# A change to a kernel

A Trainium2 kernel in raw Bass. Each change is traced through the code before it is run; then its result is given, and at the end why.

## The inputs

From the reference program:

~~~python
D_MODEL = 1024
BATCH = 1
SEQ = 512
DEPTH = 2
HEAD_DIM = 64
N_Q_HEADS = 8
N_KV_HEADS = 2
ATTN_WIDTH = N_Q_HEADS * HEAD_DIM
KV_WIDTH = N_KV_HEADS * HEAD_DIM
LRU_HEADS = 4
LRU_WIDTH = LRU_HEADS * HEAD_DIM
CONV_GROUPS = 4
CONV_WIDTH = CONV_GROUPS * HEAD_DIM
MIX_WIDTH = ATTN_WIDTH + LRU_WIDTH + CONV_WIDTH
IN_SPLITS = (ATTN_WIDTH, KV_WIDTH, KV_WIDTH, LRU_WIDTH, LRU_WIDTH, CONV_WIDTH, CONV_WIDTH, CONV_WIDTH)
IN_PROJ_WIDTH = sum(IN_SPLITS)
WINDOW = 128
BLOCK = 128
LRU_CONV_K = 4
SHORT_CONV_K = 3
LRU_C = 8.0
D_FF = ((8 * D_MODEL // 3 + 127) // 128) * 128
N_SUBLAYERS = 3
N_MOD = 3 * N_SUBLAYERS
EPS = 1e-6
NEG_INF = -1e30
GRID_W = 64
CTX_LEN = 256
N_MIXERS = 4
QBLOCK = 128
ROPE_BASE = 10000.0
LN_EPS = 1e-5
RMS_EPS = 1e-6
NEG_INF_2 = -1e30
DEEPNORM_ALPHA = (2.0 * DEPTH) ** 0.25
DEEPNORM_BETA = (8.0 * DEPTH) ** -0.25
MLA_HEADS = 16
MLA_NOPE_DIM = 64
MLA_ROPE_DIM = 32
MLA_V_DIM = 64
MLA_Q_LORA = 384
MLA_KV_LORA = 256
NA_HEADS = 16
NA_ROWS = 8
def setup_inputs(seed=0):
    out = dict(first_inputs(seed))
    for name, value in second_inputs(seed + 1).items():
        if name != "x":
            out[name + "_2"] = value
    return out
def setup_inputs(seed=0):
    import zlib
    import numpy as np
    out = dict(_drawn_inputs(seed))
    spreads = {}
    factors = {'attn_sinks': 2.971,
     'lru_gate_a_b': 8.0,
     'lru_gate_x_b': 8.0,
     'g_final': 2.831,
     'ctx_2': 5.454,
     'ada_b_2': 8.0,
     'ffn_conv_b_2': 37.583,
     'mla_q_norm_2': 8.0,
     'mla_kv_norm_2': 8.0,
     'mla_w_qb_2': 4.497,
     'na_rpb_2': 64.0}
    for name, (base, spread) in spreads.items():
        noise = np.random.default_rng([zlib.crc32(name.encode()), seed]).standard_normal(out[name].shape)
        drawn = base * np.exp(spread * noise) if base else spread * noise
        out[name] = jnp.asarray(drawn.astype(out[name].dtype))
    for name, factor in factors.items():
        out[name] = (out[name] * factor).astype(out[name].dtype)
    return out
~~~

## The kernel

This version passes the check below. Parts that the changes do not touch are left out, as marked.

~~~python
import numpy as np
import concourse.bass as bass
from concourse import mybir
F32 = mybir.dt.float32
F32R = mybir.dt.float32r
ACT = mybir.ActivationFunctionType
ALU = mybir.AluOpType
AX_X = mybir.AxisListType.X
ds = bass.ds
P = 128
D = 1024
S = 512
C = 256
KD = D // P
DEPTH = 2
FF = 2816
FC = FF // P
# ... lines 18 to 25 left out
NQ, HD = 8, 64
EPS_RMS, EPS_LN = 1e-6, 1e-5
ALPHA = (2.0 * DEPTH) ** 0.25
NEG = -1e30
# ... lines 30 to 32 left out
PER = 4
LQ, LKV, NOPE, ROPE = 384, 256, 64, 32
DQ = NOPE + ROPE
GRID, NA_ROWS, NA_COLS, QC, KC_ = 64, 8, 16, 16, 32
ROWS = S // GRID
WIDE = QC + KC_
BAND = [min(max(j * QC - NA_COLS // 2, 0), GRID - KC_) for j in range(GRID // QC)]
class Counts:
    def __init__(self):
        self.at = {}
# ... lines 43 to 49 left out
        self.eng, self.sem, self.n = eng, sem, 0
    def step(self, ins):
        ins.then_inc(self.sem, 1)
        self.n = self.n + 1
        return self.n
    def wait(self, value):
        self.eng.wait_ge(self.sem, value)
    def link(self, ins):
        self.wait(self.step(ins))
# ... lines 59 to 101 left out
    wp = weight_panels(w)
    return dict(kind="gu", iters=n // 2, shapes=[(KD, 2 * P)] * 2, n=n, wait_h=norm_first, gemv=gemv, conv=conv, k0=k0, N=N, ctx=ctx,
                dma=lambda i, j: [(None, wp[:, :, ds((j if conv is None else 1 - j) * FF + k0 * P + (i * 2 if j else i) * (P if j else 2 * P), 2 * P)])],
                totals=dict(g_read=n // 2, product=n // 2, hid_hi=n // 2, hid_lo=n // 2,
                            g_affine=n // 2 if conv is not None else 0, g_conv=n // 2 if conv is not None else 0,
                            u_affine=n // 2 if conv is not None else 0))
SUMS = {None: {}, "ln": {}, "square": dict(squared=KD, square_summed=1), "mean": dict(mean_summed=1)}
# ... lines 109 to 112 left out
    return dict(squared=KD - n, pre_summed=1)
def dn_step(w, half, gate, gemv, N=S, ctx=False, sums=None):
    k0, nk = HALVES[half]
    wp = weight_panels(w)
    return dict(kind="dn", iters=KD // 2, shapes=[(nk, P)] * 2, nk=nk, gate=gate, gemv=gemv, N=N, ctx=ctx, sums=sums,
                dma=lambda i, j: [(None, wp[:, k0:k0 + nk, ds(j * P + i * (2 * P), P)])],
                totals=dict(down0=KD // 2, down1=KD // 2, **(squares_before_tail(1) if sums == "square" else SUMS[sums])))
def proj_step(dma, gate, gemvs=(), ctx_gate=None, sums=None, order=tuple(range(KD))):
    return dict(kind="proj", iters=2, shapes=[(KD, 2 * P)] * 2, gate=gate, gemvs=list(gemvs), ctx_gate=ctx_gate, sums=sums, order=order, N=S, ctx=False,
                dma=dma, totals=dict(proj0=2, proj1=2, **(squares_before_tail(2) if sums == "square" else SUMS[sums])))
# ... lines 123 to 162 left out
    wp = weight_panels(a["mla_w_in_2"][0])
# ... lines 164 to 168 left out
    return dict(kind="mla_in", iters=1, shapes=[(KD, hi - lo) for lo, hi in spans] + [(KD, P)],
                dma=dma,
                totals=dict(low_out=4, low_sq=5, low_sum=2, low_dev=2, low_full=5, low_hi=5, low_lo=5,
                            pe_rot=1, pe_key=1, rope_in=48))
# ... lines 173 to 183 left out
    return dict(kind="mla", iters=n, shapes=[(3, PER * DQ), (2, PER * P)], dma=dma,
                totals=dict(fill_made=11 * n, fill_out=11 * n, q_rot=n,
                            s_made=pairs * n, s_max=units * n, s_exp=units * n, s_shared=units * n,
                            turned0=units * n, turned1=units * n, copied0=units * n, copied1=units * n,
                            s_weighted=pairs * n, s_kept=PER * n))
# ... lines 189 to 199 left out
    return dict(kind="na", iters=1, shapes=[(KD, 2 * P)] * len(NA_PANELS), dma=dma,
                totals=dict(fill_made=na_made(32), fill_out=33, bias_in0=PER // 2 * n * 16 * ROWS, bias_in1=PER // 2 * n * 16 * ROWS,
                            bias_made=2 * NA_ALL, na_mask=16, band_in=n * 16 * 4 * ROWS, s_biased=NA_ALL,
                            s_made=NA_ALL, s_max=NA_ALL, s_exp=NA_ALL, turned0=NA_ALL, turned1=NA_ALL,
                            copied0=NA_ALL, copied1=NA_ALL, s_weighted=NA_ALL, s_shared=NA_ALL, s_kept=KD, h_hi=KD, h_ready=KD))
# ... lines 205 to 228 left out
        tot.update(deviation=1)
    if mode == "ln_x":
        tot.update(centred=KD)
# ... lines 232 to 236 left out
        tot.update(x_new=KD)
    if mode in ("rms_h", "mod_h") or then:
        tot.update(h_full=KD, h_hi=KD, h_ready=KD)
    return dict(kind="norm", mode=mode, A=A, B=B, N=N, ctx=ctx, dst=dst, then=then, fused=fused, totals=tot)
# ... lines 241 to 244 left out
        tot.update(half_used=1, half_added=1, squared=2 * n, square_summed=2)
    if g is not None:
        tot.update(x_new=KD)
    return dict(kind="rms", then=then, tail=tail, mods=mods, g=g, totals=tot)
# ... lines 249 to 252 left out
        tot.update(ctx_used=1)
    return dict(kind="ln", tail=tail, A=A, B=B, then=then, totals=tot)
def end_step(tail, A, B):
    return dict(kind="end", tail=tail, A=A, B=B,
                totals=dict(half_used=1, half_added=1, mean_summed=2, centred=2 * KD, squared=2 * KD, square_summed=2, deviation=2, r_made=2, r_spread=2,
                            x_scaled=2 * KD, x_new=2 * KD, o_tr=4, o_out=4))
def mods_step(need, lo, hi, plus=(), half=()):
    return dict(kind="mods", need=need, spans=[(lo, hi, lo)] if isinstance(lo, int) else lo, plus=plus, half=half, totals={})
def plan_block1(a, col):
# ... lines 262 to 264 left out
    for l in range(DEPTH):
# ... lines 266 to 269 left out
        before = steps[-1] if l else None
# ... lines 271 to 274 left out
        if l == 0:
            steps += [dict(kind="context", totals=dict(hc_tr=KD, hc_in=KD))]
        steps += [
                  gu_step(w_gu[0], 1, False, free[2]),
# ... lines 279 to 285 stand in the diff
                  dn_step(w_dn[1], 0, m(8), free[1]),
                  gu_step(w_gu[1], 1, False, free[2]),
                  ]
        if l == DEPTH - 1:
# ... lines 290 to 309 stand in the diff
    wp = weight_panels(w)
    heads = w[0:512, :].rearrange("(g i d) n -> d g i n", g=2, d=HD)
    def dma(i, j):
        c = ds(j * 2 * P + i * (4 * P), 2 * P)
        return [(("k", 4, 8, 0, P), wp[:, 4:8, c]),
                (("k", 0, 4, 0, HD), heads[:, 0, :, c]),
                (("k", 0, 4, HD, P), heads[:, 1, :, c])]
    return dma
def build(nc, a, out):
    rows = vector_rows(a)
    col, at = {}, 0
# ... lines 321 to 329 left out
    for st in PLAN:
# ... lines 331 to 344 left out
    for st, following in zip(streams, streams[1:] + [None]):
        st["following"] = following
    for before, st in zip(PLAN, PLAN[1:]):
        st["pre"] = before if before["kind"] in ("rms", "ln") else None
    totals = Counts()
    for st in PLAN:
# ... lines 351 to 355 left out
    def sb(name, shape, dt=F32, at=None):
        size = 4 * int(np.prod(shape[1:]))
        off = place[0] if at is None else at
        if at is None:
            place[0] += -(-size // 32) * 32
        assert base + off + size <= nc.sbuf_usable_end, (name, base + off + size, nc.sbuf_usable_end)
        return nc.alloc_sbuf_tensor_at(name, shape, dt, offset=base + off)
# ... lines 363 to 366 left out
    h_hi = sb("h_hi", [P, KD * S], F32R)
    h_lo = sb("h_lo", [P, KD * S], F32R)
    raw = sb("raw", [P, 2, 2048])
    w_hi = sb("w_hi", [P, 2, 2048], F32R)
    w_lo = sb("w_lo", [P, 2, 2048], F32R)
    g_raw_at = place[0]
# ... lines 373 to 377 left out
    tmp = place[0]
# ... lines 379 to 387 left out
    ident = sb("ident", [P, P])
# ... lines 389 to 397 left out
    mq = sb("mq", [P, 4, S], at=hid)
    mk = sb("mk", [P, S], at=hid + 8192)
    mv = sb("mv", [P, 4, P], at=hid + 10240)
    lx = sb("lx", [P, 2, S], at=hid + 12288)
    lg = sb("lg", [P, 2, S], at=hid + 16384)
    sbt = sb("sbt", [P, 2, S], at=hid + 20480)
    sct = sb("sct", [P, 2, S], at=hid + 24576)
    sxt = sb("sxt", [P, 2, S], at=hid + 28672)
    alibi = sb("alibi", [P, NQ, 2 * P], at=hid + 32768)
# ... lines 407 to 413 stand in the diff
    lt = sb("lt", [P, 2, S], at=tmp + 12288)
    gate_w = sb("gate_w", [P, 2, 2, P], at=spare + 8192)
    small = sb("small", [P, 256], at=spare + 10240)
    sinks = small[:, 0:NQ]
    lsp = small[:, 16:16 + 4 * 2]
    sm = lambda k, n=4: small[:, 32 + 4 * k:32 + 4 * k + n]
# ... lines 420 to 465 left out
    ps_all = nc.alloc_psum_tensor("ps_all", [P, 8, S], F32)
    ps_g, ps_u, ps_d = ps_all[:, 0:2, :], ps_all[:, 2:4, :], ps_all[:, 4:6, :]
# ... lines 468 to 471 left out
    ln_stats = ps_all[:, 5, :], ps_all[:, 7, :]
    ps_mod, ps_s = ps_all[:, 6, :], ps_all[:, 7, :]
    names = sorted(set(totals.at) | {"raw_in0", "raw_in1", "w_split_hi", "w_split_lo", "panel_used",
                                     "gemv_in0", "gemv_in1", "gemv_done", "gemv_reduced", "rows_in", "const_in", "x_rows_in", "c_rows_in",
# ... lines 476 to 481 stand in the diff
        return slice(k * S + h * HT, k * S + (h + 1) * HT)
    def tail_name(t):
        return {"dn": "down", "proj": "proj"}[t["kind"]]
# ... lines 485 to 492 left out
    def w_view(t, slot, shape):
        nk, n = shape
        return t[:, slot, 0:nk * n].rearrange("p (k n) -> p k n", n=n)
    def ahead(st, i, j, last):
        per = len(st["shapes"])
        if j + 2 < per:
            return st, i, j + 2
        if not last:
            return st, i + 1, j + 2 - per
        f = st["following"]
        return (f, 0, j + 2 - per) if f is not None else None
# ... lines 504 to 556 left out
        for st in PLAN:
# ... lines 558 to 579 left out
                            sp.wait_ge(sem["gates_i"], b["gates_i"])
                        sp.dma_start(gate_w[q:q + HD, m, h // 2, q:q + HD], a[name][l, h]).then_inc(sem["misc_in"], 16)
# ... lines 582 to 605 left out
                    sp.wait_ge(sem["fill_out"], b["fill_out"] + (8 * i + 4 if i else 3))
# ... lines 607 to 667 left out
    def _(pool):
# ... lines 669 to 672 left out
        pool.memset(gate_w[:, :, :, :], 0.0).then_inc(sem["consts"], 1)
        pool.memset(table[:, :, :], 0.0).then_inc(sem["table_zero"], 1)
        def split_lo(target):
# ... lines 676 to 678 left out
            if in_parts(st):
                pool.wait_ge(sem["w_part_hi"], number(st, i, j) + 1 - ctx_first)
                nc.gpsimd.tensor_tensor(part_view(w_lo, st, j, 0), part_view(raw, st, j, 0), part_view(w_hi, st, j, 0).bitcast(F32), ALU.subtract).then_inc(sem["w_part_lo"], 1)
                pool.wait_ge(sem["w_split_hi"], number(st, i, j) + 1)
                nc.gpsimd.tensor_tensor(part_view(w_lo, st, j, 1), part_view(raw, st, j, 1), part_view(w_hi, st, j, 1).bitcast(F32), ALU.subtract).then_inc(sem["w_split_lo"], 1)
# ... lines 684 to 686 left out
            nc.gpsimd.tensor_tensor(v(w_lo), v(raw), v(w_hi).bitcast(F32), ALU.subtract).then_inc(sem["w_split_lo"], 1)
        def h_low(b, n, k, N, full, to):
            hi, lo = to
            pool.wait_ge(sem["h_hi"], b["h_hi"] + n + 1)
            nc.gpsimd.tensor_tensor(lo[:, k * N:(k + 1) * N], full, hi[:, k * N:(k + 1) * N].bitcast(F32),
                                    ALU.subtract).then_inc(sem["h_ready"], 1)
        split_lo((streams[0], 0, 0))
        split_lo((streams[0], 0, 1))
        for st in PLAN:
            b = st["base"]
            if st.get("inside"):
                continue
            if st["kind"] == "norm" and "h_ready" in st["totals"]:
# ... lines 700 to 712 stand in the diff
                if st["ctx"]:
                    for k in range(KD):
                        h_low(b, KD + k, k, C, o_ctx[:, k, :], (oc_hi, oc_lo))
# ... lines 716 to 721 left out
            elif st["kind"] == "na":
                pool.wait_ge(sem["na_mask"], 16)
                def made(u):
                    i, m = u // NA_N, u % NA_N
                    pair, j = m // 4, m % 4
                    if j == 0:
                        pool.wait_ge(sem[f"bias_in{pair}"], b[f"bias_in{pair}"] + (i + 1) * (2 * 16 * ROWS))
# ... lines 729 to 770 left out
        def high(n):
            h, k = n // KD, n % KD
            act.wait_ge(sem["h_full"], b["h_full"] + n + 1)
            c0 = st["then"][1] + k
            nc.scalar.activation(h_hi[:, half(k, h)], scaled[:, n % 2, :], ACT.Identity, bias=modc[:, c0:c0 + 1]).then_inc(sem["h_hi"], 1)
# ... lines 776 to 801 left out
        def high(n):
            h, k = n // KD, n % KD
            act.wait_ge(sem["h_full"], b["h_full"] + n + 1)
            nc.scalar.activation(h_hi[:, half(k, h)], scaled[:, n % 2, :], ACT.Identity, bias=lbs_col[:, k:k + 1]).then_inc(sem["h_hi"], 1)
        def keep(h):
            nc.scalar.activation(r_sb[:, h * HT:(h + 1) * HT], ln_stats[h][:, 0:HT], ACT.Copy).then_inc(sem["r_kept"], 1)
# ... lines 808 to 823 left out
    def end_act(st, b, act):
        square_of = squares.rearrange("p k n -> p (k n)")
        c_b = st["B"]
        def square(n):
# ... lines 828 to 830 left out
        def deviation(h):
            act.wait_ge(sem["square_summed"], b["square_summed"] + h + 1)
            nc.scalar.activation(dev_col[:, 2 * h:2 * h + 2], ln_stats[h][:, 0:2], ACT.Sqrt, bias=eps[:, 1:2]).then_inc(sem["deviation"], 1)
        def shifted(n):
            h, k = n // KD, n % KD
            act.wait_ge(sem["x_scaled"], b["x_scaled"] + n + 1)
            nc.scalar.activation(x[:, half(k, h)], x[:, half(k, h)], ACT.Identity, bias=colv[:, c_b + k:c_b + k + 1]).then_inc(sem["x_new"], 1)
        def rows_out(t):
            act.wait_ge(sem["o_tr"], b["o_tr"] + t + 1)
            nc.scalar.activation(x_out[:, t, :].rearrange("p (c n) -> p c n", c=2), ps_all[:, row_banks[t]:row_banks[t] + 2, :], ACT.Copy).then_inc(sem["o_out"], 1)
# ... lines 841 to 852 left out
            shifted(n)
        rows_out(2)
# ... lines 855 to 901 stand in the diff
            nm, es, su = (sm(q * 6 + t) for t in (1, 2, 3))
            nc.scalar.activation(es, nm, ACT.Exp, bias=sinks_col(h))
# ... lines 904 to 934 stand in the diff
            return nc.scalar.activation(low[:, k, 0:C], cbank[:, c * C:(c + 1) * C], ACT.Copy)
        places = [[(0, ps_g[:, 0, :], 0), (1, ps_g[:, 1, :], 1)], [(2, ps_u[:, 0, :], 0), (3, ps_u[:, 1, :], 1)], [(4, ps_g[:, 0, :], 0)]]
        def square(k0, k1):
# ... lines 938 to 941 left out
        def deviation(n):
            act.wait_ge(sem["low_sum"], b["low_sum"] + n + 1)
            pair = ((ps_g[:, 1, :], ps_s[:, 0:C]), (ps_u[:, 1, :], ps_mod[:, 0:C]))[n]
# ... lines 945 to 947 left out
        for j in range(3):
            act.wait_ge(sem["panel_used"], st["p0"] + j + 1)
# ... lines 950 to 955 left out
        act.wait_ge(sem["panel_used"], st["p0"] + 4)
        act.wait_ge(sem["rope_in"], 48)
        nc.scalar.activation(low_pe[:, C:T], ps_u[:, 0, :], ACT.Copy)
        nc.scalar.activation(low_pe[:, 0:C], ps_d[:, 1, 0:C], ACT.Copy).then_inc(sem["low_out"], 1)
# ... lines 960 to 965 left out
        nc.scalar.activation(kr[:, 0:C], low_pe[:, 0:C], ACT.Copy).then_inc(sem["act_chain"], 1)
# ... lines 967 to 981 left out
                act.wait_ge(sem["panel_used"], st["p0"] + 2 * i + 2)
# ... lines 983 to 1004 left out
            ins.then_inc(sem["fill_out"], 1)
# ... lines 1006 to 1017 left out
        def copy(u, g):
            n = u % MLA_N
            act.wait_ge(sem["turned0"], b["turned0"] + 2 * u + g + 1)
            if u >= 2:
                act.wait_ge(sem["s_weighted"], b["s_weighted"] + u - 1)
            t = 2 if MLA_PAIRS[n][1] else 6
            nc.scalar.activation(half_t(n, g, 0, t), ps_all[:, 4, 0:t * HD].rearrange("p (t q) -> p t q", q=HD), ACT.Copy).then_inc(sem["copied0"], 1)
        def keep(u):
            i, n = u // MLA_N, u % MLA_N
            hp, ctx, q = MLA_PAIRS[n]
            act.wait_ge(sem["s_weighted"], b["s_weighted"] + u + 1)
            N, to = (C, o_ctx) if ctx else (S, o_lat)
            nc.scalar.activation(to[:, 2 * i + hp, :], ps_all[:, 6, 0:N], ACT.Copy).then_inc(sem["s_kept"], 1)
# ... lines 1031 to 1058 left out
                act.wait_ge(sem["panel_used"], st["p0"] + na_panel(parts[-1]) + 1)
# ... lines 1060 to 1077 left out
            ins.then_inc(sem["fill_out"], 1)
        def exps(u):
            act.wait_ge(sem["s_max"], b["s_max"] + u + 1)
            if u >= 2:
                for h in range(2):
                    act.wait_ge(sem[f"turned{h}"], b[f"turned{h}"] + u - 1)
            for g in range(2):
                at = lambda t: stat[:, 8 * (u % 2) + 2 * t + g:8 * (u % 2) + 2 * t + g + 1]
                ins = nc.scalar.activation(prob_n[:, u % 2, g, :], ps_all[:, 2 * (u % 2) + g, :], ACT.Exp, bias=at(1), accum_out=at(2))
            ins.then_inc(sem["s_exp"], 1)
        def copy(u):
            act.wait_ge(sem["turned0"], b["turned0"] + u + 1)
            if u >= 2:
                act.wait_ge(sem["s_weighted"], b["s_weighted"] + u - 1)
            nc.scalar.activation(half_nt(u, 0), ps_all[:, 4, :].rearrange("p (u q) -> p u q", q=HD), ACT.Copy).then_inc(sem["copied0"], 1)
        def keep(u):
            act.wait_ge(sem["s_weighted"], b["s_weighted"] + u + 1)
            nc.scalar.activation(on_lat[:, u // 4, :].rearrange("p (r j q) -> p r j q", **permuted), ps_all[:, 6, :].rearrange("p (j r q) -> p r j q", **permuted),
                                 ACT.Copy).then_inc(sem["s_kept"], 1)
        def high(k):
            act.wait_ge(sem["s_kept"], b["s_kept"] + k + 1)
            nc.scalar.activation(h_hi[:, k * S:(k + 1) * S], on_lat[:, k, :], ACT.Copy).then_inc(sem["h_hi"], 1)
# ... lines 1100 to 1121 left out
    def _(act):
        ch = Chain(act, sem["act_chain"])
# ... lines 1124 to 1128 left out
                act.wait_ge(sem["panel_used"], n - 1)
# ... lines 1130 to 1134 left out
            act.wait_ge(sem["panel_used"], number(st, i, j) - 1)
# ... lines 1136 to 1146 left out
                act.wait_ge(sem["panel_used"], number(st, i, j) - 1)
# ... lines 1148 to 1154 left out
                act.wait_ge(sem["panel_used"], number(st, i, j) - 1)
# ... lines 1156 to 1171 left out
        for st in PLAN:
# ... lines 1173 to 1227 left out
                def high(i):
                    act.wait_ge(sem["product"], pr + i + 1)
                    nc.scalar.activation(hid_hi[:, ds(i * (2 * N), 2 * N)].rearrange("p (c n) -> p c n", c=2), prod_t[:, :, 0:N],
                                         ACT.Copy).then_inc(sem["hid_hi"], 1)
# ... lines 1232 to 1313 left out
            elif st["kind"] == "gather":
                act.wait_ge(sem["s_kept"], b["s_kept"])
                for k in range(KD):
                    nc.scalar.activation(h_hi[:, k * S:(k + 1) * S], (o_lat if st["ctx"] else on_lat)[:, k, :], ACT.Copy).then_inc(sem["h_hi"], 1)
                if st["ctx"]:
# ... lines 1319 to 1377 stand in the diff
                    pe.wait_ge(sem[f"at_pt{n // 2}"], b[f"at_pt{n // 2}"] + h)
                for j in range(2):
                    if n == 0 and j == 0:
                        continue
# ... lines 1382 to 1385 left out
        def values(h):
            i, g = h // 2, h % 2
            for n in range(2):
                pe.wait_ge(sem[f"at_pt{n}"], b[f"at_pt{n}"] + h + 1)
            if h >= 2 and g == 0:
                pe.wait_ge(sem["y_at"], b["y_at"] + i)
            for n in range(4):
                o = ps_s[g * HD:(g + 1) * HD, n * P:(n + 1) * P]
                for j in range(1 if n == 0 else 0, 2):
# ... lines 1395 to 1410 stand in the diff
            for k in ((0, 1, 2), (3, 4))[n]:
                pe.wait_ge(sem["low_sq"], b["low_sq"] + k + 1)
                first, last = k == 3 * n, k == 2 + 2 * n
                nc.tensor.matmul((ps_g, ps_u)[n][:, 1, :], mean_m[:, :], low_squares[n][:, k - 3 * n, C:T], start=first, stop=last)
                ins = nc.tensor.matmul((ps_s, ps_mod)[n][:, 0:C], mean_m[:, :], low_squares[n][:, k - 3 * n, 0:C], start=first, stop=last)
# ... lines 1416 to 1418 left out
        for j in range(4):
# ... lines 1420 to 1422 left out
            whi, wlo = (w_view(t, j % 2, st["shapes"][j]) for t in (w_hi, w_lo))
            if j == 0:
# ... lines 1425 to 1434 left out
                first_panel(st, [bank for bank, c0, c1, c in plans[j]]).then_inc(sem["panel_used"], 1)
# ... lines 1436 to 1906 left out
        def triple(o, whi, wlo, mhi, mlo, first, last):
            nc.tensor.matmul(o, whi, mhi, start=first, stop=False)
            nc.tensor.matmul(o, whi, mlo, start=False, stop=False)
            return nc.tensor.matmul(o, wlo, mhi, start=False, stop=last)
# ... lines 1911 to 2281 left out
    def mixer_dve(st, b, dve, ch, mix_gemv):
        l = st["l"]
        V = nc.vector
        cw = lambda name, t, c, taps: colv[:, col[name] + (l * taps + t) * 2 + c:col[name] + (l * taps + t) * 2 + c + 1]
# ... lines 2286 to 2291 left out
        V.tensor_scalar(s, z2, 1.0, None, ALU.mult).then_inc(sem["lam_in"], 1)
        dve.wait_ge(sem["lam_exp"], b["lam_exp"] + 1)
# ... lines 2294 to 2305 left out
        V.tensor_scalar(lsp[:, 4:6], s, -8.0, None, ALU.mult).then_inc(sem["lru_q"], 1)
        dve.wait_ge(sem["in_evac"], b["in_evac"] + 1)
        for c in range(2):
            ch.link(V.tensor_scalar(cx[:, c, :], lx[:, c, :], cw("lconv_w", 3, c, 4), cb("lconv_b", c), ALU.mult, ALU.add))
            for t in (1, 2, 3):
                o = cx[:, c, t:]
                ins = V.scalar_tensor_tensor(o, lx[:, c, 0:S - t], cw("lconv_w", 3 - t, c, 4), o, ALU.mult, ALU.add)
                if t < 3:
# ... lines 2314 to 2390 stand in the diff
        V = nc.vector
        for half, (ready, t_, ps, off) in enumerate((("g_affine", gate_t, ps_g, FC), ("u_affine", prod_t, ps_u, 0))):
# ... lines 2393 to 2427 left out
    def share(dve, ch, s_, ready, o):
        dve.wait_ge(sem["s_exp"], ready)
        ch.link(nc.vector.reciprocal(s_(3), s_(2)))
        nc.vector.tensor_scalar(o, ident[:, :], s_(3), None, ALU.mult).then_inc(sem["s_shared"], 1)
# ... lines 2432 to 2449 left out
        def copy(u, g):
            n = u % MLA_N
            dve.wait_ge(sem["turned1"], b["turned1"] + 2 * u + g + 1)
            if u >= 2:
                dve.wait_ge(sem["s_weighted"], b["s_weighted"] + u - 1)
            t = 2 if MLA_PAIRS[n][1] else 6
            V.tensor_copy(half_t(n, g, 1, t), ps_all[:, 5, 0:t * HD].rearrange("p (t q) -> p t q", q=HD)).then_inc(sem["copied1"], 1)
# ... lines 2457 to 2496 left out
        def copy(n):
            dve.wait_ge(sem["turned1"], b["turned1"] + n + 1)
            if n >= 2:
                dve.wait_ge(sem["s_weighted"], b["s_weighted"] + n - 1)
            V.tensor_copy(half_nt(n, 1), ps_all[:, 5, :].rearrange("p (u q) -> p u q", q=HD)).then_inc(sem["copied1"], 1)
# ... lines 2502 to 2511 left out
    def _(dve):
# ... lines 2513 to 2562 left out
        for st in PLAN:
# ... lines 2564 to 2582 left out
            elif kind == "norm":
# ... lines 2584 to 2586 left out
                A = lambda k: cols_of[:, st["A"] + k:st["A"] + k + 1]
                B = lambda k: cols_of[:, st["B"] + k:st["B"] + k + 1]
# ... lines 2589 to 2729 left out
                def mix_gemv(n):
                    if n < len(st["gemvs"]):
                        n_gemv[0] += 16
                        gemv(st["gemvs"][n], 0, 0, n_gemv[0])
# ... lines 2734 to 2779 left out
~~~

## The check

Each version is built for the chip and then run in the instruction-level simulator with its race detector on. The run must end, and the outputs must be finite and agree with the reference within bounds. A version can fail by a data race, a semaphore race, a deadlock, NaN or inf, wrong values, a read of memory that it has not written, or a refusal by the build. The simulator fills memory that was never written with NaN and refuses most reads of bytes that still belong to an earlier tile.

## Change 1, to the kernel above

~~~diff
--- before.py
+++ after.py
@@ -279,7 +279,7 @@
                   dn_step(w_dn[0], 1, m(2), free[3], sums="square")]
         steps += [rms_step((m(4), m(3)), steps[-1], mods_step(l * MOD_PANELS + 24, m(3), m(6), plus=[(m(4), gn(1))])),
                   mixer_step(a, l, [range(27, 32), range(70, 76)][l]),
-                  proj_step(mixer_out_dma(a["w_out"][l]), m(5), [range(32, 36), range(76, 81)][l], sums="square", order=(4, 5, 6, 7, 0, 1, 2, 3))]
+                  proj_step(mixer_out_dma(a["w_out"][l]), m(5), [range(32, 36), range(76, 81)][l], sums="square", order=MIX_ORDER)]
         steps += [rms_step((m(7), m(6)), steps[-1], mods_step(l * MOD_PANELS + 36, m(6), m(9), plus=[(m(7), gn(2))], half=[m(8)]))]
         free = [(36, 42, 46, 51), (81, 87, 91, None)][l]
         steps += [gu_step(w_gu[1], 0, True, free[0]),
@@ -290,20 +290,24 @@
             steps += [mods_of(0), norm_step("mod_h", CTX_COL + KD, CTX_COL, N=C, ctx=True, dst="c0")]
         steps += [dn_step(w_dn[1], 1, m(8), free[3], sums="square")]
     return steps
+MIX_PANELS = ("lx", "kv", "q0", "q1", "sc", "sx", "sb", "lg")
+MIX_FILLS = ((0,), (1,), (2, 3), (4,), (5, 6), (7,), (8,), (9,))
+MIX_ORDER = (0, 1, 6, 7, 2, 4, 5, 3)
 def mixer_step(a, l, gemvs):
     wp = weight_panels(a["w_in"][l])
-    starts = [768, 1024, 1536, 1792, 1280, 512]
+    starts = {"lx": 768, "kv": 512, "sc": 1536, "sx": 1792, "sb": 1280, "lg": 1024}
     def dma(i, j):
-        if j < 6:
-            return [(None, wp[:, :, starts[j]:starts[j] + 2 * P])]
+        name = MIX_PANELS[j]
+        if name in starts:
+            return [(None, wp[:, :, starts[name]:starts[name] + 2 * P])]
         out = []
         for c in range(2):
             for g in range(2):
-                head = g * 4 + 2 * (j - 6) + c
+                head = g * 4 + 2 * int(name[1]) + c
                 out.append((("cols", (2 * c + g) * HD, HD), wp[:, :, head * HD:head * HD + HD]))
         return out
     return dict(kind="mixer", iters=1, shapes=[(KD, 2 * P)] * 8, dma=dma, l=l, gemvs=list(gemvs), w=a["w_in"][l],
-                totals=dict(in_evac=8, lconv=2, gates_mm=2, gates_r=2, gates_i=2, lru_t=1, lru_m=1, lru_q=1, lru_h=1,
+                totals=dict(in_evac=13, mix_fill=5, lconv=2, gates_mm=2, gates_r=2, gates_i=2, lru_t=1, lru_m=1, lru_q=1, lru_a=1, lru_s=1,
                             gelu=1, y_lru=1, y_sc=1, lam_in=1, lam_exp=1, at_s_read=8, at_s=8, at_max=8, at_exp=8, at_p=8, at_t0=8, at_t1=8, at_pt0=8, at_pt1=8,
                             at_o=8, y_at=4, h_hi=8, h_ready=8, misc_in=160))
 def mixer_out_dma(w):
@@ -407,7 +411,7 @@
     att = sb("att", [P, 2, 4, 2 * P], at=hid + 40960)
     att_t = sb("att_t", [P, 2, 8, P], at=spare)
     accs = (acc, sb("acc_1", [P, 2, GP], at=spare + 4096))
-    diags = sb("diags", [P, 2, 4, P], at=tmp + 8192)
+    diags = sb("diags", [P, 2, 4, P], at=g_raw_at + 8192)
     cx = sb("cx", [P, 2, S], at=tmp)
     ga = sb("ga", [P, 2, S], at=tmp + 4096)
     gx = sb("gx", [P, 2, S], at=tmp + 8192)
@@ -476,6 +480,8 @@
                                      "consts", "act_chain", "dve_chain", "pool_chain", "stored", "table_in", "table_zero", "wide_in",
                                      "part_used", "w_part_hi", "w_part_lo"})
     sem = {n: nc.alloc_semaphore(n) for n in names}
+    def mixed(k):
+        return mq[:, k, :] if k < 4 else lt[:, k - 4, :] if k < 6 else sxt[:, k - 6, :]
     def src(st):
         return (hc, C) if st["ctx"] else (x, S)
     def half(k, h):
@@ -700,13 +706,11 @@
                 for k in range(KD):
                     h_low(b, k, k, st["N"], full_t[:, k % 2, 0:st["N"]], dst_of(st))
             elif st["kind"] == "mixer":
-                for j in range(6):
+                for j in range(7):
                     split_lo(ahead(st, 0, j, True))
-                order = [(4, lt[:, 0, :]), (5, lt[:, 1, :]), (6, sxt[:, 0, :]), (7, sxt[:, 1, :])] + [(i, mq[:, i, :]) for i in range(4)]
-                for j in (6, 7):
-                    split_lo(ahead(st, 0, j, True))
-                for n, (k, full) in enumerate(order):
-                    h_low(b, n, k, S, full, (h_hi, h_lo))
+                for n, k in enumerate(MIX_ORDER):
+                    h_low(b, n, k, S, mixed(k), (h_hi, h_lo))
+                split_lo(ahead(st, 0, 7, True))
             elif st["kind"] == "gather":
                 for k in range(KD):
                     h_low(b, k, k, S, (o_lat if st["ctx"] else on_lat)[:, k, :], (h_hi, h_lo))
@@ -855,47 +859,30 @@
         rows_out(3)
     def mixer_act(st, b, act, split_hi):
         l = st["l"]
-        dest = [lx[:, :, :], lg[:, :, :], sct[:, :, :], sxt[:, :, :], sbt[:, :, :], None, mq[:, 0:2, :], mq[:, 2:4, :]]
+        dest = dict(lx=lx[:, :, :], q0=mq[:, 0:2, :], q1=mq[:, 2:4, :], sc=sct, sx=sxt, sb=sbt, lg=lg)
         def evac(j):
             act.wait_ge(sem["panel_used"], st["p0"] + j + 1)
             pair = (ps_g, ps_u)[j % 2]
-            if j == 5:
+            if MIX_PANELS[j] == "kv":
                 nc.scalar.activation(mk[:, :], pair[:, 0, :], ACT.Copy)
                 nc.scalar.activation(mv[:, :, :].rearrange("p a b -> p (a b)"), pair[:, 1, :], ACT.Copy).then_inc(sem["in_evac"], 1)
             else:
-                nc.scalar.activation(dest[j], pair[:, :, :], ACT.Copy).then_inc(sem["in_evac"], 1)
+                nc.scalar.activation(dest[MIX_PANELS[j]], pair[:, :, :], ACT.Copy).then_inc(sem["in_evac"], 1)
             split_hi(ahead(st, 0, j, True))
-        act.wait_ge(sem["lam_in"], b["lam_in"] + 1)
-        nc.scalar.activation(sm(14, 2), sm(17, 2), ACT.Exp).then_inc(sem["lam_exp"], 1)
-        evac(0)
-        evac(1)
-        evac(2)
+        def fill_out(f):
+            j, c = 3 + f // 2, f % 2
+            if c:
+                act.wait_ge(sem["panel_used"], st["p0"] + j + 1)
+            else:
+                act.wait_ge(sem["mix_fill"], b["mix_fill"] + f // 2 + 1)
+            nc.scalar.activation(dest[MIX_PANELS[j]][:, c, :], ps_all[:, 2 + f % 2, :], ACT.Copy).then_inc(sem["in_evac"], 1)
+            if c and j < 7:
+                split_hi(ahead(st, 0, j, True))
         bc = lambda name, c: colv[:, col[name] + l * 2 + c:col[name] + l * 2 + c + 1]
-        for c in range(2):
-            act.wait_ge(sem["gates_mm"], b["gates_mm"] + 1)
-            nc.scalar.activation(ga[:, c, :], ps_d[:, c, :], ACT.Sigmoid, bias=bc("gate_a_b", c)).then_inc(sem["gates_r"], 1)
-        evac(3)
-        evac(4)
-        for c in range(2):
-            act.wait_ge(sem["gates_mm"], b["gates_mm"] + 2)
-            nc.scalar.activation(gx[:, c, :], ps_d[:, c, :], ACT.Sigmoid, bias=bc("gate_x_b", c)).then_inc(sem["gates_i"], 1)
-        act.wait_ge(sem["lru_q"], b["lru_q"] + 1)
-        act.wait_ge(sem["gates_r"], b["gates_r"] + 2)
-        for c in range(2):
-            ins = nc.scalar.activation(lt[:, c, :], ga[:, c, :], ACT.Tanh, scale=lsp[:, c:c + 1])
-        ins.then_inc(sem["lru_t"], 1)
-        act.wait_ge(sem["lru_t"], b["lru_t"] + 1)
-        evac(5)
-        for c in range(2):
-            ins = nc.scalar.activation(ga[:, c, :], ga[:, c, :], ACT.Exp, scale=lsp[:, 4 + c:5 + c])
-        ins.then_inc(sem["act_chain"], 1)
-        evac(6)
-        evac(7)
-        act.wait_ge(sem["lru_m"], b["lru_m"] + 1)
-        nc.scalar.activation(lt[:, :, :], lt[:, :, :], ACT.Sqrt, scale=2.0)
-        nc.scalar.activation(lg[:, :, :], lg[:, :, :], ACT.Gelu_apprx_tanh).then_inc(sem["gelu"], 1)
-        def high(n, k, full):
-            nc.scalar.activation(h_hi[:, k * S:(k + 1) * S], full, ACT.Copy).then_inc(sem["h_hi"], 1)
+        def gate(m, to, bias, done):
+            for c in range(2):
+                act.wait_ge(sem["gates_mm"], b["gates_mm"] + m + 1)
+                nc.scalar.activation(to[:, c, :], ps_d[:, c, :], ACT.Sigmoid, bias=bc(bias, c)).then_inc(sem[done], 1)
         def exps(h):
             q = h % 2
             act.wait_ge(sem["at_max"], b["at_max"] + h + 1)
@@ -904,31 +891,57 @@
             for n in range(4):
                 ins = nc.scalar.activation(att[:, q, n, :], att[:, q, n, :], ACT.Exp, bias=nm[:, n:n + 1], accum_out=su[:, n:n + 1])
             ins.then_inc(sem["at_exp"], 1)
-        exps(0)
-        act.wait_ge(sem["y_lru"], b["y_lru"] + 1)
-        high(0, 4, lt[:, 0, :])
-        high(1, 5, lt[:, 1, :])
-        act.wait_ge(sem["y_sc"], b["y_sc"] + 1)
-        high(2, 6, sxt[:, 0, :])
-        high(3, 7, sxt[:, 1, :])
-        for h in range(1, NQ):
-            exps(h)
-            pt_copy(act, b, h - 1)
-        pt_copy(act, b, NQ - 1)
+        def first_copy(h):
+            act.wait_ge(sem["at_t0"], b["at_t0"] + h + 1)
+            if h >= 2:
+                act.wait_ge(sem["at_o"], b["at_o"] + h - 1)
+            nc.scalar.activation(att_t[:, h % 2, 0:4, :], ps_d[:, 0, :].rearrange("p (j q) -> p j q", q=P), ACT.Copy).then_inc(sem["at_pt0"], 1)
+        def keep(i):
+            act.wait_ge(sem["at_o"], b["at_o"] + 2 * i + 2)
+            nc.scalar.activation(mq[:, i, :], ps_s[:, :], ACT.Copy).then_inc(sem["y_at"], 1)
+        def high(n):
+            k = MIX_ORDER[n]
+            if k < 4:
+                act.wait_ge(sem["y_at"], b["y_at"] + k + 1)
+            else:
+                name = "y_lru" if k < 6 else "y_sc"
+                act.wait_ge(sem[name], b[name] + 1)
+            nc.scalar.activation(h_hi[:, k * S:(k + 1) * S], mixed(k), ACT.Copy).then_inc(sem["h_hi"], 1)
+        act.wait_ge(sem["lam_in"], b["lam_in"] + 1)
+        nc.scalar.activation(sm(14, 2), sm(17, 2), ACT.Exp).then_inc(sem["lam_exp"], 1)
+        evac(0)
+        evac(1)
+        gate(0, ga, "gate_a_b", "gates_r")
+        act.wait_ge(sem["lru_q"], b["lru_q"] + 1)
+        act.wait_ge(sem["gates_r"], b["gates_r"] + 2)
+        for c in range(2):
+            ins = nc.scalar.activation(lt[:, c, :], ga[:, c, :], ACT.Tanh, scale=lsp[:, c:c + 1])
+        ins.then_inc(sem["lru_t"], 1)
+        evac(2)
+        gate(1, gx, "gate_x_b", "gates_i")
+        act.wait_ge(sem["lru_t"], b["lru_t"] + 1)
+        for c in range(2):
+            ins = nc.scalar.activation(ga[:, c, :], ga[:, c, :], ACT.Exp, scale=lsp[:, 4 + c:5 + c])
+        ins.then_inc(sem["lru_a"], 1)
+        act.wait_ge(sem["lru_m"], b["lru_m"] + 1)
+        nc.scalar.activation(lt[:, :, :], lt[:, :, :], ACT.Sqrt, scale=2.0).then_inc(sem["lru_s"], 1)
+        for u in range(NQ):
+            exps(u)
+            if u >= 3 and u % 2:
+                keep(u // 2 - 1)
+            for f in MIX_FILLS[u]:
+                fill_out(f)
+            if u == NQ - 1:
+                nc.scalar.activation(lg[:, :, :], lg[:, :, :], ACT.Gelu_apprx_tanh).then_inc(sem["gelu"], 1)
+            first_copy(u)
+        for n in range(7):
+            high(n)
+        keep(3)
+        high(7)
+        split_hi(ahead(st, 0, 7, True))
     def sinks_col(h):
         head = h // 2 + 4 * (h % 2)
         return sinks[:, head:head + 1]
-    def pt_copy(act, b, h):
-        act.wait_ge(sem["at_t0"], b["at_t0"] + h + 1)
-        if h >= 2:
-            act.wait_ge(sem["at_o"], b["at_o"] + h - 1)
-        nc.scalar.activation(att_t[:, h % 2, 0:4, :], ps_d[:, 0, :].rearrange("p (j q) -> p j q", q=P), ACT.Copy).then_inc(sem["at_pt0"], 1)
-        if h % 2 == 1:
-            i = h // 2
-            act.wait_ge(sem["at_o"], b["at_o"] + 2 * i + 2)
-            nc.scalar.activation(mq[:, i, :], ps_s[:, :], ACT.Copy).then_inc(sem["y_at"], 1)
-            act.wait_ge(sem["y_at"], b["y_at"] + i + 1)
-            nc.scalar.activation(h_hi[:, i * S:(i + 1) * S], mq[:, i, :], ACT.Copy).then_inc(sem["h_hi"], 1)
     def mla_in_act(st, b, act, split_hi):
         def evac(k, bank, cbank, c):
             nc.scalar.activation(low[:, k, C:T], bank, ACT.Copy)
@@ -1319,59 +1332,57 @@
                     for k in range(KD):
                         nc.scalar.activation(oc_hi[:, k * C:(k + 1) * C], o_ctx[:, k, :], ACT.Copy).then_inc(sem["h_hi"], 1)
     def mixer_pe(st, b, pe, reduce_gemv, triple, first_panel):
-        for j in range(8):
-            pair = (ps_g, ps_u)[j % 2]
+        gemvs = st["gemvs"]
+        def weights(j):
             pe.wait_ge(sem["w_split_lo"], st["p0"] + j + 1)
-            if j >= 2:
-                pe.wait_ge(sem["in_evac"], b["in_evac"] + j - 1)
-            whi, wlo = (w_view(t, j % 2, st["shapes"][j]) for t in (w_hi, w_lo))
-            if j == 0:
-                first_panel(st, [pair[:, c, :] for c in range(2)]).then_inc(sem["panel_used"], 1)
-                continue
+            return [w_view(t, j % 2, st["shapes"][j]) for t in (w_hi, w_lo)]
+        def rows_of(o, j, c):
+            whi, wlo = weights(j)
+            cc = slice(c * P, (c + 1) * P)
             for k in range(KD):
-                hh, hl = (t[:, k * S:(k + 1) * S] for t in (h_hi, h_lo))
-                for c in range(2):
-                    cc = slice(c * P, (c + 1) * P)
-                    if j == 5 and c == 1:
-                        continue
-                    ins = triple(pair[:, c, :], whi[:, k, cc], wlo[:, k, cc], hh, hl, k == 0, k == KD - 1)
-            if j == 5:
-                for t in range(4):
-                    tt = slice(t * P, (t + 1) * P)
-                    for k in range(KD):
-                        hh, hl = (u[:, k * S:(k + 1) * S][:, tt] for u in (h_hi, h_lo))
-                        ins = triple(pair[:, 1, tt], hh, hl, whi[:, k, P:2 * P], wlo[:, k, P:2 * P], k == 0, k == KD - 1)
-            ins.then_inc(sem["panel_used"], 1)
-            if 2 <= j <= 6 and j - 2 < len(st["gemvs"]):
-                reduce_gemv(st["gemvs"][j - 2])
-            if j in (2, 4):
-                m = j // 2 - 1
-                pe.wait_ge(sem["lconv"], b["lconv"] + 2)
-                if m == 0:
-                    pe.wait_ge(sem["misc_in"], 16 * 10 * (st["l"] + 1))
-                else:
-                    pe.wait_ge(sem["gates_r"], b["gates_r"] + 2)
-                for c in range(2):
-                    ins = nc.tensor.matmul(ps_d[:, c, :], gate_w[:, m, c, :], cx[:, c, :], start=True, stop=True)
-                ins.then_inc(sem["gates_mm"], 1)
-        pe.wait_ge(sem["in_evac"], b["in_evac"] + 8)
-        pe.wait_ge(sem["gates_i"], b["gates_i"] + 2)
+                ins = triple(o, whi[:, k, cc], wlo[:, k, cc], h_hi[:, k * S:(k + 1) * S], h_lo[:, k * S:(k + 1) * S], k == 0, k == KD - 1)
+            return ins
+        def tokens_of(o, j, c):
+            whi, wlo = weights(j)
+            for t in range(4):
+                tt = slice(t * P, (t + 1) * P)
+                for k in range(KD):
+                    hh, hl = (u[:, k * S:(k + 1) * S][:, tt] for u in (h_hi, h_lo))
+                    ins = triple(o[:, tt], hh, hl, whi[:, k, c * P:(c + 1) * P], wlo[:, k, c * P:(c + 1) * P], k == 0, k == KD - 1)
+            return ins
+        def gates(m):
+            pe.wait_ge(sem["lconv"], b["lconv"] + 2)
+            if m == 0:
+                pe.wait_ge(sem["misc_in"], 16 * 10 * (st["l"] + 1))
+            else:
+                pe.wait_ge(sem["gates_r"], b["gates_r"] + 2)
+            for c in range(2):
+                ins = nc.tensor.matmul(ps_d[:, c, :], gate_w[:, m, c, :], cx[:, c, :], start=True, stop=True)
+            ins.then_inc(sem["gates_mm"], 1)
+        def fill(f):
+            j, c = 3 + f // 2, f % 2
+            if f >= 2:
+                pe.wait_ge(sem["in_evac"], b["in_evac"] + f + 2)
+            rows_of(ps_all[:, 2 + f % 2, :], j, c).then_inc(sem["panel_used" if c else "mix_fill"], 1)
         def scores(h):
             i, g = h // 2, h % 2
             pr = slice(g * HD, (g + 1) * HD)
-            pair = (ps_g, ps_u)[g]
-            if h >= 2:
-                pe.wait_ge(sem["at_s_read"], b["at_s_read"] + h - 1)
+            if h == 0:
+                pe.wait_ge(sem["in_evac"], b["in_evac"] + 3)
+            else:
+                pe.wait_ge(sem["at_s_read"], b["at_s_read"] + h)
+            if h == 4:
+                pe.wait_ge(sem["in_evac"], b["in_evac"] + 5)
             for n in range(4):
                 q = mq[pr, i, n * P:(n + 1) * P]
-                o = pair[:, n // 2, (n % 2) * 2 * P:(n % 2 + 1) * 2 * P]
+                o = ps_g[:, n // 2, (n % 2) * 2 * P:(n % 2 + 1) * 2 * P]
                 if n == 0:
                     ins = nc.tensor.matmul(o[:, P:2 * P], q, mk[pr, 0:P], start=True, stop=True)
                 else:
                     ins = nc.tensor.matmul(o, q, mk[pr, (n - 1) * P:(n + 1) * P], start=True, stop=True)
             ins.then_inc(sem["at_s"], 1)
-        def weigh(h):
-            i, g = h // 2, h % 2
+        def turn(h):
+            g = h % 2
             pe.wait_ge(sem["at_p"], b["at_p"] + h + 1)
             for n in range(4):
                 if h >= 1 and n % 2 == 0:
@@ -1395,16 +1406,29 @@
                     ins = nc.tensor.matmul(o, mv[:, n - 1 + j, g * HD:(g + 1) * HD], att_t[:, g, 2 * n + j, :],
                                            start=(j == 0 or n == 0), stop=(j == 1))
             ins.then_inc(sem["at_o"], 1)
+        weights(0)
+        first_panel(st, [ps_g[:, c, :] for c in range(2)]).then_inc(sem["panel_used"], 1)
+        rows_of(ps_u[:, 0, :], 1, 0)
+        tokens_of(ps_u[:, 1, :], 1, 1).then_inc(sem["panel_used"], 1)
+        gates(0)
+        reduce_gemv(gemvs[0])
+        pe.wait_ge(sem["in_evac"], b["in_evac"] + 1)
+        rows_of(ps_g[:, 0, :], 2, 0)
+        rows_of(ps_g[:, 1, :], 2, 1).then_inc(sem["panel_used"], 1)
+        gates(1)
+        reduce_gemv(gemvs[1])
         scores(0)
-        for h in range(NQ):
-            if h + 1 < NQ:
-                scores(h + 1)
-            if h >= 1:
-                values(h - 1)
-            weigh(h)
-            if h == 2:
-                for n in range(5, len(st["gemvs"])):
-                    reduce_gemv(st["gemvs"][n])
+        pe.wait_ge(sem["gates_i"], b["gates_i"] + 2)
+        for u in range(NQ):
+            for f in MIX_FILLS[u]:
+                fill(f)
+            if u in (1, 3, 4, 6) and (1, 3, 4, 6).index(u) + 2 < len(gemvs):
+                reduce_gemv(gemvs[(1, 3, 4, 6).index(u) + 2])
+            if u + 1 < NQ:
+                scores(u + 1)
+            turn(u)
+            if u:
+                values(u - 1)
         values(NQ - 1)
     def mla_in_pe(st, b, pe, triple, first_panel, sum_half, spread_half):
         def sums(n):
@@ -2314,77 +2338,78 @@
                     ch.link(ins)
             ins.then_inc(sem["lconv"], 1)
         mix_gemv(1)
-        mix_gemv(2)
-        dve.wait_ge(sem["in_evac"], b["in_evac"] + 4)
-        ch.link(V.tensor_tensor(sct[:, :, :], sct[:, :, :], sxt[:, :, :], ALU.mult))
-        for c in range(2):
-            ch.link(V.tensor_scalar(sxt[:, c, :], sct[:, c, :], cw("sconv_w", 2, c, 3), None, ALU.mult))
-            for t in (1, 2):
-                o = sxt[:, c, t:]
-                ch.link(V.scalar_tensor_tensor(o, sct[:, c, 0:S - t], cw("sconv_w", 2 - t, c, 3), o, ALU.mult, ALU.add))
-        dve.wait_ge(sem["in_evac"], b["in_evac"] + 5)
-        V.tensor_tensor(sxt[:, :, :], sxt[:, :, :], sbt[:, :, :], ALU.mult).then_inc(sem["y_sc"], 1)
-        mix_gemv(3)
         dve.wait_ge(sem["lru_t"], b["lru_t"] + 1)
         ch.link(V.tensor_scalar(lx[:, :, :], lt[:, :, :], 1.0, None, ALU.add))
         ch.link(V.reciprocal(lx[:, :, :], lx[:, :, :]))
         V.tensor_tensor(lt[:, :, :], lt[:, :, :], lx[:, :, :], ALU.mult).then_inc(sem["lru_m"], 1)
-        mix_gemv(4)
-        dve.wait_ge(sem["gates_i"], b["gates_i"] + 2)
-        ch.link(V.tensor_tensor(gx[:, :, :], gx[:, :, :], cx[:, :, :], ALU.mult))
         for q in range(2):
             ch.link(V.memset(att[:, q, 0, 0:P], NEG))
         dve.wait_ge(sem["misc_in"], 160 * (l + 1))
+        heads = lambda t, n: t.rearrange("p (o k) -> p o k", o=1).broadcast_to([P, n, 2 * P])
         def soften(h):
             q, head = h % 2, h // 2 + 4 * (h % 2)
-            pair = (ps_g, ps_u)[q]
             mx, nm, es, su = (sm(q * 6 + t) for t in range(4))
             dve.wait_ge(sem["at_s"], b["at_s"] + h + 1)
             if h >= 2:
                 dve.wait_ge(sem["at_t1"], b["at_t1"] + h - 1)
                 V.memset(att[:, q, 0, 0:P], NEG)
-            ch.step(V.scalar_tensor_tensor(att[:, q, 0, P:2 * P], pair[:, 0, P:2 * P], HD ** -0.5, alibi[:, head, P:2 * P], ALU.mult, ALU.add))
-            ch.step(V.scalar_tensor_tensor(att[:, q, 1, :], pair[:, 0, 2 * P:4 * P], HD ** -0.5, alibi[:, head, :], ALU.mult, ALU.add))
-            for n in (2, 3):
-                last = V.scalar_tensor_tensor(att[:, q, n, :], pair[:, 1, (n - 2) * 2 * P:(n - 1) * 2 * P], HD ** -0.5, alibi[:, head, :], ALU.mult, ALU.add)
-                if n == 2:
-                    ch.step(last)
-            last.then_inc(sem["at_s_read"], 1)
+            ch.step(V.scalar_tensor_tensor(att[:, q, 0, P:2 * P], ps_g[:, 0, P:2 * P], HD ** -0.5, alibi[:, head, P:2 * P], ALU.mult, ALU.add))
+            ch.step(V.scalar_tensor_tensor(att[:, q, 1, :], ps_g[:, 0, 2 * P:4 * P], HD ** -0.5, alibi[:, head, :], ALU.mult, ALU.add))
+            V.scalar_tensor_tensor(att[:, q, 2:4, :], ps_g[:, 1, :].rearrange("p (n k) -> p n k", k=2 * P), HD ** -0.5, heads(alibi[:, head, :], 2),
+                                   ALU.mult, ALU.add).then_inc(sem["at_s_read"], 1)
             dve.wait_ge(sem["at_s_read"], b["at_s_read"] + h + 1)
             ch.link(V.tensor_reduce(mx, att[:, q, :, :], AX_X, ALU.max))
-            ch.link(V.tensor_scalar(mx, mx, sinks_col(h), None, ALU.max))
-            V.tensor_scalar(nm, mx, -1.0, None, ALU.mult).then_inc(sem["at_max"], 1)
+            V.tensor_scalar(nm, mx, sinks_col(h), -1.0, ALU.max, ALU.mult).then_inc(sem["at_max"], 1)
         def share(h):
             q = h % 2
             mx, nm, es, su = (sm(q * 6 + t) for t in range(4))
             dve.wait_ge(sem["at_exp"], b["at_exp"] + h + 1)
             ch.link(V.tensor_tensor(su, su, es, ALU.add))
             ch.link(V.reciprocal(su, su))
-            for n in range(4):
-                ins = V.tensor_scalar(diags[:, q, n, :], ident[:, :], su[:, n:n + 1], None, ALU.mult)
-            ins.then_inc(sem["at_p"], 1)
+            V.tensor_tensor(diags[:, q, :, :], ident.rearrange("p (o q) -> p o q", o=1).broadcast_to([P, 4, P]),
+                            su.rearrange("p (n o) -> p n o", o=1).broadcast_to([P, 4, P]), ALU.mult).then_inc(sem["at_p"], 1)
         def copy(h):
             dve.wait_ge(sem["at_t1"], b["at_t1"] + h + 1)
             if h >= 2:
                 dve.wait_ge(sem["at_o"], b["at_o"] + h - 1)
             V.tensor_copy(att_t[:, h % 2, 4:8, :], ps_d[:, 1, :].rearrange("p (j q) -> p j q", q=P)).then_inc(sem["at_pt1"], 1)
         soften(0)
-        dve.wait_ge(sem["gelu"], b["gelu"] + 1)
-        ch.link(V.memset(lt[:, :, 0:1], 1.0))
-        ch.link(V.tensor_tensor(gx[:, :, :], gx[:, :, :], lt[:, :, :], ALU.mult))
-        for c in range(2):
-            ch.link(V.tensor_tensor_scan(lx[:, c, :], ga[:, c, :], gx[:, c, :], 0.0, ALU.mult, ALU.add))
-        V.tensor_tensor(lt[:, :, :], lx[:, :, :], lg[:, :, :], ALU.mult).then_inc(sem["y_lru"], 1)
-        for h in range(NQ):
-            if h:
-                copy(h - 1)
-            share(h)
-            if h + 1 < NQ:
-                soften(h + 1)
-            if h == 0:
+        dve.wait_ge(sem["gates_i"], b["gates_i"] + 2)
+        ch.link(V.tensor_tensor(gx[:, :, :], gx[:, :, :], cx[:, :, :], ALU.mult))
+        for u in range(NQ):
+            share(u)
+            if u == 0:
+                mix_gemv(2)
+            elif u == 1:
+                dve.wait_ge(sem["lru_s"], b["lru_s"] + 1)
+                dve.wait_ge(sem["lru_a"], b["lru_a"] + 1)
+                ch.link(V.memset(lt[:, :, 0:1], 1.0))
+                ch.link(V.tensor_tensor(gx[:, :, :], gx[:, :, :], lt[:, :, :], ALU.mult))
+                for c in range(2):
+                    ch.link(V.tensor_tensor_scan(lx[:, c, :], ga[:, c, :], gx[:, c, :], 0.0, ALU.mult, ALU.add))
+            elif u == 2:
+                mix_gemv(3)
+            elif u == 3:
+                mix_gemv(4)
+            elif u == 5:
+                dve.wait_ge(sem["in_evac"], b["in_evac"] + 9)
+                ch.link(V.tensor_tensor(sct[:, :, :], sct[:, :, :], sxt[:, :, :], ALU.mult))
+                for c in range(2):
+                    ch.link(V.tensor_scalar(sxt[:, c, :], sct[:, c, :], cw("sconv_w", 2, c, 3), None, ALU.mult))
+                    for t in (1, 2):
+                        o = sxt[:, c, t:]
+                        ch.link(V.scalar_tensor_tensor(o, sct[:, c, 0:S - t], cw("sconv_w", 2 - t, c, 3), o, ALU.mult, ALU.add))
+            elif u == 6:
+                dve.wait_ge(sem["in_evac"], b["in_evac"] + 11)
+                V.tensor_tensor(sxt[:, :, :], sxt[:, :, :], sbt[:, :, :], ALU.mult).then_inc(sem["y_sc"], 1)
+            if u + 1 < NQ:
+                soften(u + 1)
+            copy(u)
+            if u == 4:
                 for n in range(5, len(st["gemvs"])):
                     mix_gemv(n)
-        copy(NQ - 1)
+        dve.wait_ge(sem["gelu"], b["gelu"] + 1)
+        V.tensor_tensor(lt[:, :, :], lx[:, :, :], lg[:, :, :], ALU.mult).then_inc(sem["y_lru"], 1)
     def conv_taps(st, b, i, dve, ch):
         N, p0 = st["N"], st["p0"]
         wc, bc = st["conv"]
~~~

### Trace

1. Hunks in order.
- Plan: the output projection takes `order=MIX_ORDER`. `MIX_PANELS`, `MIX_FILLS` and `MIX_ORDER` are new. The panel order becomes lx, kv, q0, q1, sc, sx, sb, lg. Totals become `in_evac=13`, `mix_fill=5`, plus `lru_a` and `lru_s`.
- `diags` moves from `tmp + 8192` to `g_raw_at + 8192`.
- `mixed(k)` names the eight mixed rows in `mq`, `lt` and `sxt`.
- Pool: seven splits, eight `h_low`, one split.
- ScalarE: three whole evacuations, then `fill_out(f)` inside the head loop; Gelu moves to the last trip, Sqrt gets `lru_s`, and the copies to `h_hi` come at the end.
- TensorE: `fill(f)` in banks 2 and 3; all scores go to banks 0 and 1.
- VectorE: softmax operands are broadcast, LRU and short convolution work is spread over trips 1, 5 and 6, and `y_lru` comes last.

2. Counts. `evac(0..2)` gives 3 increments of `in_evac`, and fills 0 to 9 give 10, so 13 matches. Even fills raise `mix_fill` (5) and odd ones `panel_used` (3 + 5 = 8, as before). Fill f uses panel `3 + f // 2`: q1, sc, sx, sb, lg. All ten appear once in `MIX_FILLS`, in ascending order. The counts close.

3. Could a fill overwrite an unread bank? `fill(f)` waits for `in_evac` at f + 2. The evacuation of f - 2 is increment number 3 + (f - 2) + 1 = f + 2. For f = 2 that is 4, and for f = 9 it is 11, fill 7's. Fills 0 and 1 reuse the kv banks; `scores(0)` waited for 3 beforehand. Bank reuse closes.

4. Does the loop deadlock? At u = 0, TensorE makes fill 0, then `scores(1)` waits for `at_s_read` 1 from `soften(0)`, and `turn(0)` waits for `at_p` 1 from `share(0)`. VectorE goes on to `soften(1)`, which needs only `scores(1)`, then `copy(0)`, which needs `turn(0)`. At u = 3, `values(2)` needs `y_at` 1. ScalarE's `keep(0)` at u = 3 needs `at_o` 2, raised by `values(1)` in TensorE's trip 2. At u = 7, `values(6)` needs `y_at` 3, from `keep(2)`, which needs `at_o` 6 from trip 6. No cycle there.

5. Waits between fills and other work. `scores(4)` in trip 3 waits for `in_evac` 5, after q1's fills 0 and 1 (ScalarE trips 0 and 1). VectorE's u = 5 waits for 9: fills up to 5 are out in ScalarE's trip 4. Its u = 6 waits for 11: fill 7 is out in trip 5. So sc, sx and sb are complete before their reads, and ScalarE never needs those VectorE results before its own earlier trip. This closes.

6. GEMV reductions. TensorE reduces 0 and 1 before `scores(0)`, then 2, 3, 4, 5 at u = 1, 3, 4, 6. VectorE makes 2 at u = 0, 3 at u = 2, 4 at u = 3, 5 at u = 4. Each sum is made in a trip before its reduction. The body of `gemv` is left out; the order seen has no cycle.

7. LRU path on ScalarE. `gate(0)` writes `ga`; Tanh reads it after `gates_r` + 2. Exp rewrites `ga` after `lru_t`. VectorE multiplies `lt` and raises `lru_m`; Sqrt waits for it and raises `lru_s`. VectorE's u = 1 waits for `lru_s` and `lru_a` before touching `lt` and `ga`. Every producer and consumer on one engine has its own wait here, closed by those lines.

8. Panel splits. `evac(j)` and odd `fill_out` call `split_hi(ahead(st, 0, j, True))` for j = 0..6, and j = 7 is called at the end. Pool has the same sequence. Fill 4 (panel 5) in trip 3 needs the split issued after fill 1 in trip 1. No wait points forward.

9. `h_hi` is rewritten by `high(0)` after `fill_out(9)` waited for `panel_used` + 8, so the last projection has read `h_hi` and `h_lo`. `high(n)` waits for `y_at`, `y_lru` or `y_sc` before reading `mixed(k)`. `h_low` waits for `h_hi`. The `mq` row i is overwritten by `keep(i)` only after `at_o` 2i + 2, later than its scores. These close.

10. New VectorE operands. `att[:, q, 2:4, :]` pairs with a PSUM view of 2 x 256 and a broadcast alibi; only one tensor input is in PSUM. `diags` takes `ident` and `su` broadcast over 4 x 128. `soften(h)` waited for `at_t1` h - 1 before the slot's `diags` are reused. Shapes are consistent. `diags` now lies 8192 bytes past `g_raw_at`; the tensors allocated there are left out, so an overlap cannot be judged.

11. Gelu. At u = 7 ScalarE issues `fill_out(9)`: wait for `panel_used` + 8, then `nc.scalar.activation(dest[MIX_PANELS[j]][:, c, :], ps_all[:, 2 + f % 2, :], ACT.Copy).then_inc(sem["in_evac"], 1)` with j = 7, c = 1, so the destination is `lg[:, 1, :]`. `if c and j < 7` is false, so no split follows. The next ScalarE instruction is `nc.scalar.activation(lg[:, :, :], lg[:, :, :], ACT.Gelu_apprx_tanh)`. Does anything wait for increment 13 of `in_evac` in between? No line does. Gelu reads and rewrites the 2 KiB per partition that the copy is still writing.

12. Is queue order enough? ScalarE's queue is strict FIFO, but the Trainium skill, on VectorE and the DRAIN, says that a same-engine read-after-write is not safe without a semaphore. It measured stale reads there and for a ScalarE accumulator read as the next op's scale, and says the compiler also treats such a pair as needing a semaphore. It allows that an intervening op removed the staleness; here none intervenes.

13. Was this ordered before? Formerly `evac(1)` wrote `lg`; VectorE later waited for `in_evac` + 4 and afterwards raised `lru_m`, and ScalarE waited for `lru_m` before Sqrt and Gelu. That chain proved the copy complete. The new Gelu has left it: `lru_m` is waited for before trip 0, and fill 9 comes in trip 7. Fill 8's half, in trip 6, is no better proven: the latest `in_evac` wait on another engine is 11, and fill 8 is increment 12; nor does ScalarE, before Gelu, wait for anything issued after another engine's wait for its later increments `at_pt0` 7 or `at_exp` 8. By contrast `high` still waits for its own engine's `y_at` before reading `mq`.

14. Weighing. Counts, bank reuse, loop order and the LRU waits close. The unordered pair `fill_out(9)` then Gelu on `lg` exists on every schedule, twice per run (one per layer). No deadlock was found that would stop the run first. The possible overlap of `diags` is undecidable and, if its accesses are unordered, would count as a race too. The forecast is a data race on `lg`.

Verdict before the run: it fails with a data race (chance of passing: 10 in 100).

### Result

The version failed with a data race.

~~~text
RaceCondition: Single-core race (core 0)
READ(lg_82) without proper synchronization with prior op WRITE(lg_82) which is Activation instruction #215, but this READ is only synchronized with Activation instructions through #214.
Prior Instruction I-3307 : ACT Activation wait:S[mix_fill]>=5 out=[dt.float32@lg_82_set:[[1024, 128], [1, 512]]] in=[dt.float32@ps_all_set+1024:[[4096, 128], [1, 512]], 0, 1, 0] func=ActivationFunctionType.Copy  update:S[in_evac]++1
Current Instruction I-3321 : ACT Activation out=[dt.float32@lg_82_set:[[1024, 128], [1, 1024]]] in=[dt.float32@lg_82_set:[[1024, 128], [1, 1024]], 0, 1, 0] func=ActivationFunctionType.Gelu_apprx_tanh  update:S[gelu]++1
~~~

## Trying a fix

Steps 11 and 13 found it. The READ is Gelu (I-3321); the WRITE, #215 (I-3307, `mix_fill` >= 5), is `fill_out(8)`, step 13's half of `lg`. ScalarE is proven only through #214. Gelu must wait for `in_evac` 13, which covers fill 9 too.

~~~diff
--- before.py
+++ after.py
@@ -933,4 +933,5 @@
                 fill_out(f)
             if u == NQ - 1:
+                act.wait_ge(sem["in_evac"], b["in_evac"] + 13)
                 nc.scalar.activation(lg[:, :, :], lg[:, :, :], ACT.Gelu_apprx_tanh).then_inc(sem["gelu"], 1)
             first_copy(u)
~~~

Three whole evacuations and ten fills raise `in_evac` to exactly 13 above its base, all on ScalarE before Gelu, so the wait ends and orders both halves of `lg`. No count changes and no cycle arises, since the wait depends only on earlier ScalarE work. The risk is a second fault hidden behind this one, in the tail copies, the moved `diags` or the second layer's six GEMVs. The printed waits there close, so a pass is likely. Chance of passing: 84 in 100.

The patched version passed the check.

The run confirms that the wait for 13 closes the race and that the check finds no second fault; the patched version was not run on a chip. The patch cures the fault. It gives up only the overlap of Gelu with the end of the copy before it, and keeps the rest of the change.

## Why change 1 failed

The rule that decides comes from the message and from the Trainium skill's VectorE page: a same-engine read after write with no explicit drain between needs a semaphore wait. Before the change, VectorE's wait for `in_evac` + 4, followed by `lru_m`, protected `lg`.

Harm on a chip is unclear. The page measured stale ScalarE reads only for an accumulator output used as the next scale, and Gelu streams 512 elements before it reaches fill 9's half.

The trace in hindsight. The forecast was right. Step 13 decided it: "the latest `in_evac` wait on another engine is 11, and fill 8 is increment 12". Steps 11 and 12 led with fill 9, while the message names fill 8; both lacked the wait. Step 6 rested on the left-out body of `gemv`. Step 10's open doubt about `diags` rested on left-out allocations; the patched version keeps that placement and passed, which settles the overlap for the checker, not for a chip.

To carry over. When a change moves a ScalarE or VectorE instruction next to, or behind, writes of its operand on the same engine, check which wait or explicit drain now proves each of those writes complete, since queue order is not accepted there and the earlier proof may have come through another engine's wait.
